# A change to a kernel

A Trainium2 kernel in raw Bass. Each change is traced through the code before it is run; then its result is given, and at the end why.

## The inputs

From the reference program:

~~~python
D_MODEL = 1024
BATCH = 1
SEQ = 256
DEPTH = 2
N_META = 16
GRID_W = 64
NORM_EPS = 1e-6
SC_WIDTH = D_MODEL // 2
SC_KERNEL = 3
GLA_HEADS = 4
GLA_DV = (D_MODEL // 2) // GLA_HEADS
GLA_DK = GLA_DV // 2
GLA_GATE_RANK = 16
GLA_GATE_TAU = 16.0
GLA_CHUNK = 64
MIX_SPLIT_SIZES = [SC_WIDTH] * 3 + [GLA_HEADS * GLA_DK] * 2 + [GLA_HEADS * GLA_DV] * 2 + [GLA_GATE_RANK] * 2
MIX_IN = sum(MIX_SPLIT_SIZES)
ATT_HEAD_DIM = 64
ATT_HEADS = D_MODEL // ATT_HEAD_DIM
ATT_KV_HEADS = 4
ATT_GROUP = ATT_HEADS // ATT_KV_HEADS
ATT_BLOCK = 128
ROPE_THETA = 10000.0
ATT_IN = ATT_HEADS * ATT_HEAD_DIM + 2 * ATT_KV_HEADS * ATT_HEAD_DIM
MOE_GROUPS = 4
MOE_EXPERTS_PER_GROUP = 8
N_EXPERTS = MOE_GROUPS * MOE_EXPERTS_PER_GROUP
MOE_TOP_K = 2
MOE_D_FF = 256
N_EVEN = (DEPTH + 1) // 2
N_ODD = DEPTH // 2
kernel_name = "hybrid_conv_gla_axialgqa_hmoe_encoder"
_drawn_inputs = setup_inputs
def setup_inputs(seed: int = 0) -> dict:
    key = jax.random.key(seed)
    ks = jax.random.split(key, 24)
    nrm = lambda k, shape, scale: jax.random.normal(k, shape, jnp.float32) * scale
    gain = lambda k, shape: 1.0 + 0.02 * jax.random.normal(k, shape, jnp.float32)
    D = D_MODEL
    return {
        "x": nrm(ks[0], (BATCH, SEQ, D), 1.0),
        "meta_tokens": nrm(ks[1], (N_META, D), 1.0),
        "norm_mix": gain(ks[2], (DEPTH, D)),
        "norm_ffn": gain(ks[3], (DEPTH, D)),
        "norm_final": gain(ks[4], (D,)),
        "sc_w_in": nrm(ks[5], (N_EVEN, D, MIX_IN), D ** -0.5),
        "sc_conv_w": nrm(ks[6], (N_EVEN, SC_KERNEL, SC_WIDTH), SC_KERNEL ** -0.5),
        "gla_w_gate_fwd": nrm(ks[7], (N_EVEN, GLA_GATE_RANK, GLA_HEADS * GLA_DK), GLA_GATE_RANK ** -0.5),
        "gla_b_gate_fwd": nrm(ks[8], (N_EVEN, GLA_HEADS * GLA_DK), 0.1),
        "gla_w_gate_bwd": nrm(ks[9], (N_EVEN, GLA_GATE_RANK, GLA_HEADS * GLA_DK), GLA_GATE_RANK ** -0.5),
        "gla_b_gate_bwd": nrm(ks[10], (N_EVEN, GLA_HEADS * GLA_DK), 0.1),
        "gla_norm_w": gain(ks[11], (N_EVEN, GLA_DV)),
        "sc_w_out": nrm(ks[12], (N_EVEN, SC_WIDTH + GLA_HEADS * GLA_DV, D), (SC_WIDTH + GLA_HEADS * GLA_DV) ** -0.5),
        "att_w_in": nrm(ks[13], (N_ODD, D, ATT_IN), D ** -0.5),
        "att_q_norm": gain(ks[14], (N_ODD, ATT_HEAD_DIM)),
        "att_k_norm": gain(ks[15], (N_ODD, ATT_HEAD_DIM)),
        "att_w_out": nrm(ks[16], (N_ODD, ATT_HEADS * ATT_HEAD_DIM, D), (ATT_HEADS * ATT_HEAD_DIM) ** -0.5),
        "moe_w_group": nrm(ks[17], (DEPTH, D, MOE_GROUPS), D ** -0.5),
        "moe_b_group": nrm(ks[18], (DEPTH, MOE_GROUPS), 0.01),
        "moe_w_expert": nrm(ks[19], (DEPTH, D, N_EXPERTS), D ** -0.5),
        "moe_b_expert": nrm(ks[20], (DEPTH, N_EXPERTS), 0.01),
        "moe_w_gate": nrm(ks[21], (DEPTH, N_EXPERTS, D, MOE_D_FF), D ** -0.5),
        "moe_w_up": nrm(ks[22], (DEPTH, N_EXPERTS, D, MOE_D_FF), D ** -0.5),
        "moe_w_down": nrm(ks[23], (DEPTH, N_EXPERTS, MOE_D_FF, D), MOE_D_FF ** -0.5),
    }
def setup_inputs(seed=0):
    import zlib
    import numpy as np
    out = dict(_drawn_inputs(seed))
    spreads = {}
    factors = {'norm_final': 2.876,
     'att_q_norm': 5.905,
     'att_k_norm': 8.0,
     'moe_b_group': 3.386,
     'moe_b_expert': 4.371}
    for name, (base, spread) in spreads.items():
        noise = np.random.default_rng([zlib.crc32(name.encode()), seed]).standard_normal(out[name].shape)
        drawn = base * np.exp(spread * noise) if base else spread * noise
        out[name] = __import__('jax').numpy.asarray(drawn.astype(out[name].dtype))
    for name, factor in factors.items():
        out[name] = (out[name] * factor).astype(out[name].dtype)
    return out
~~~

## The kernel

This version passes the check below. Parts that the changes do not touch are left out, as marked.

~~~python
import concourse.bass as bass
from concourse import mybir
from contextlib import ExitStack
def build_program(nc: bass.Bass, A: dict, out: bass.AP):
    f32 = mybir.dt.float32
    f32r = mybir.dt.float32r
    u32 = mybir.dt.uint32
    i32 = mybir.dt.int32
    ALU = mybir.AluOpType
    ACT = mybir.ActivationFunctionType
    X = mybir.AxisListType.X
    P = 128
    SEQ, D = A["x"].shape[1], A["x"].shape[2]
    NM = A["meta_tokens"].shape[0]
    T = NM + SEQ
    KC = D // P
    TILE_AT = [0, NM, NM + P]
    TILE_N = [NM, P, P]
# ... lines 19 to 21 left out
    G, EPG, F = 4, 8, 256
# ... lines 23 to 25 left out
    NORM_TILES = [[0, 1, 2], [0, 1, 2], [0, 1, 2], [1, 2], [1, 2]]
# ... lines 27 to 29 left out
    NMIX = [len(MIX0_COLS) + 2, len(MIX1_COLS) + 2]
    UNIT = 2048
    RING = 16
    MIX_RING = 8
    MIX_BUFS = 3
    SCRATCH = 15872
    NQ = G * EPG // 4
    SLOTS = 32
    ROUNDS = -(-T // SLOTS)
# ... lines 39 to 51 left out
    with ctx:
        def sb(name, shape, dt=f32):
            return ctx.enter_context(nc.sbuf_tensor(name, shape, dt))
        made = {}
        def sem(name):
            if name not in made:
                made[name] = ctx.enter_context(nc.semaphore(name))
            return made[name]
# ... lines 60 to 62 left out
        with ExitStack() as plain:
            ring = plain.enter_context(nc.sbuf_tensor("ring", [P, RING * UNIT], f32))
            hnT = plain.enter_context(nc.sbuf_tensor("hnT", [P, KC, T], f32))
# ... lines 66 to 113 left out
        ident = consts[:, 0:128]
# ... lines 115 to 119 left out
        before = consts[:, 640:768]
# ... lines 121 to 187 left out
        B = [ctx.enter_context(nc.psum_tensor(f"bank{i}", [P, W], f32)) for i in range(8)]
# ... lines 189 to 196 left out
        def upto(n):
            return sum(len(t) for t in NORM_TILES[:n])
        HN_BEFORE = [0, 3, 6, 6, 8]
        def hnT_count(n):
            return sum(len(t) * (1 if i % 2 else 2) for i, t in enumerate(NORM_TILES[:n]) if i != 2)
        MIX_READ = [[("k", 3), ("v", 3), ("r", 3), ("ax", 4), ("ac", 4), ("ab", 4), ("out0", 3), ("out0", 6)],
                    [("kv", 3), ("q1", 2), ("q2", 2), ("out1", 2), ("out1", 4)]]
        PROJ, total = {}, 0
        for kind, count in (("g", 1), ("q", 2), ("k", 3), ("v", 3), ("r", 3), ("ax", 4), ("ac", 4), ("ab", 4),
                            ("out0", 6), ("kv", 3), ("q1", 2), ("q2", 2), ("out1", 4)):
            PROJ[kind] = total
# ... lines 208 to 214 stand in the diff
            n = mix_unit(l, 0, 0) + u
            mine = n in MIX_POOL
            return ("mix_lo_pool" if mine else "mix_lo_dve"), sum((i in MIX_POOL) == mine for i in range(n + 1))
        def low_mix(eng, ops, l, u):
            n = mix_unit(l, 0, 0) + u
            slot = u % MIX_RING
            eng.wait_ge(sem("mix_hi"), n + 1)
            ops.tensor_tensor(mix_lo[slot][:, :], slots[slot], mix_buf(u)[:, :].bitcast(f32), ALU.subtract)\
               .then_inc(sem(mix_low_done(l, u)[0]), 1)
        def wait_mix_read(eng, l, b):
            kind, count = MIX_READ[l][b]
            eng.wait_ge(sem("proj_ps"), PROJ[kind] + count)
# ... lines 227 to 233 stand in the diff
            sp.dma_start(h[:, 2, :], A["x"][0, P:2 * P, :]).then_inc(sem("h_in"), 16)
            sp.dma_start(h[0:NM, 0, :], A["meta_tokens"]).then_inc(sem("h_in"), 16)
            sp.dma_start(gain[:, :], A["norm_mix"][0:1, :].broadcast_to([P, D])).then_inc(sem("gain0_in"), 16)
# ... lines 237 to 248 left out
            def unit(l, i):
                kind, e, half = UNITS[i]
                dst = slots[RING_ORDER[l][i % RING]]
                if kind == "gu":
                    gu = dst.rearrange("p (u c n) -> p u c n", u=2, c=4)
                    for u, name in enumerate(("moe_w_gate", "moe_w_up")):
# ... lines 255 to 259 left out
            def first_units0():
# ... lines 261 to 271 left out
                for i in range(4, 8):
                    if i % 2 == 0:
                        wait_mix_read(sp, 0, NMIX[0] - 2 + (i - 4) // 2)
                    unit(0, i)
            def first_units1():
# ... lines 277 to 284 left out
                    unit(1, i)
                for i in range(12, 16):
                    if i % 2 == 0:
# ... lines 288 to 294 stand in the diff
                for half in range(2):
                    mix_block(0, b, half)
            def rest_of_units(l):
# ... lines 298 to 302 left out
                more = sp.value_load(more_rounds[0:1, l:l + 1], min_val=0, max_val=ROUNDS - 1)
                with sp.If(more > 0):
                    with sp.Fori(0, more) as r:
# ... lines 306 to 311 left out
                return more
            first_units0()
            more0 = rest_of_units(0)
            for b in range(NMIX[1]):
# ... lines 316 to 323 left out
            for i in range(2):
                sp.wait_ge(sem("hn_ready"), HN_BEFORE[4] + i + 1)
# ... lines 326 to 328 left out
        def _(pool):
# ... lines 330 to 337 left out
            pool.dma_start(wgate[2 * RANK:2 * RANK + 1, 0:256], A["gla_b_gate_fwd"]).then_inc(sem("gla_params_in"), 16)
            pool.dma_start(wgate[2 * RANK:2 * RANK + 1, 256:512], A["gla_b_gate_bwd"]).then_inc(sem("gla_params_in"), 16)
            pool.dma_start(gla_gain[:, :], A["gla_norm_w"].broadcast_to([P, DV])).then_inc(sem("gla_params_in"), 16)
# ... lines 341 to 347 stand in the diff
                low_mix(pool, nc.gpsimd, 0, u)
                if u == 12:
                    low_mix(pool, nc.gpsimd, 0, 13)
# ... lines 351 to 360 left out
            for n in (1, 3, 4):
                src = {1: A["norm_ffn"][0:1, :], 3: A["norm_ffn"][1:2, :], 4: A["norm_final"].rearrange("(a n) -> a n", a=1)}[n]
                pool.wait_ge(sem("hn_ready"), HN_BEFORE[n])
                pool.dma_start(gain[:, :], src.broadcast_to([P, D])).then_inc(sem("gain_in"), 16)
                if n == 3:
                    low_mix(pool, nc.gpsimd, 1, 0)
                    low_mix(pool, nc.gpsimd, 1, 1)
                    pool.memset(pTm[:, :, :], 0.0).then_inc(sem("pool_step"), 1)
                    pool.memset(vm[:, :, :].rearrange("p a b -> p (a b)"), 0.0).then_inc(sem("pool_step"), 1)
                    low_mix(pool, nc.gpsimd, 1, 2)
                    pool.wait_ge(sem("kv_raw"), 3)
                    pool.dma_start(vm[32:32 + NM, 1, :], vm[0:NM, 0, :]).then_inc(sem("vm_in"), 16)
        def wait_h(eng, n, i, steps):
            tiles = len(NORM_TILES[n - 1]) if n else 3
# ... lines 375 to 378 left out
            else:
                eng.wait_ge(sem(f"h_added{n // 2 - 1}"), steps * NQ * 2 * tiles + (NQ - 1) * 2 * tiles + tiles + i + 1)
        def wait_hnT(eng, n):
            eng.wait_ge(sem("hnT_act"), hnT_count(n + 1))
            eng.wait_ge(sem("hnT_dve"), hnT_count(n + 1))
        @block.scalar
        def _(act):
            link = chain(act, "act_chain")
            def norm(n, steps=None):
                tiles = NORM_TILES[n]
                act.wait_ge(sem("clear"), 1)
                link(nc.scalar.activation(junk[:, 0:3], stats[:, n, 1, :], ACT.Sqrt))
                def root(i):
                    t = tiles[i]
                    m = TILE_N[t]
                    act.wait_ge(sem("norm_var"), upto(n) + i + 1)
# ... lines 395 to 403 stand in the diff
                    nc.scalar.activation(hn[0:m, t, :], h[0:m, t, :], ACT.Square,
# ... lines 405 to 418 stand in the diff
                    if i >= 1:
                        root(i - 1)
                root(len(tiles) - 1)
            def transposes_out(n):
                for i, t in enumerate(NORM_TILES[n]):
                    m = TILE_N[t]
                    for half in range(2):
                        act.wait_ge(sem("hnT_ps"), 2 * (HN_BEFORE[n] + i) + half + 1)
                        nc.scalar.activation(hnT_hi[:, 4 * half:4 * half + 4, TILE_AT[t]:TILE_AT[t] + m],
                                             B[half][:, :].rearrange("p (c n) -> p c n", c=4)[:, :, 0:m], ACT.Copy).then_inc(sem("hnT_act"), 1)
            def round_mix(l, b, half):
                u = 2 * b + half
                at = [x % MIX_RING for x in range(2 * NMIX[0])] if l else []
                at += [x % MIX_RING for x in range(u + 1)]
                act.wait_ge(sem(f"mix_w{at[-1]}"), 16 * at.count(at[-1]))
                if u >= MIX_BUFS:
                    b0, half0 = (u - MIX_BUFS) // 2, (u - MIX_BUFS) % 2
                    if half0 == 0:
                        act.wait_ge(sem("mix_used"), l * NMIX[0] + b0 + 1)
                    else:
# ... lines 439 to 446 stand in the diff
            act.wait_ge(sem("proj_ps"), PROJ["g"] + 1)
            nc.scalar.activation(gT[0:2 * RANK, :], B[2][0:2 * RANK, 0:T], ACT.Copy).then_inc(sem("g_ev"), 1)
            for m in range(2):
                act.wait_ge(sem("proj_ps"), PROJ["q"] + m + 1)
                nc.scalar.activation(qT[:, m, :], B[3 + m][:, 0:T], ACT.Copy, scale=DK ** -0.5).then_inc(sem("q_ev"), 1)
# ... lines 452 to 463 left out
            for t in range(3):
# ... lines 465 to 468 left out
                nc.scalar.activation(v[0:n, t, :], B[3 + t][0:n, :], ACT.Copy).then_inc(sem("v_ev"), 1)
            round_mix(0, 3, 0)
            for m in range(2):
                act.wait_ge(sem("kT_ps"), m + 1)
                nc.scalar.activation(kT[:, m, :], B[6 + m][:, 0:T], ACT.Copy).then_inc(sem("kT_ev"), 1)
# ... lines 474 to 480 left out
            for m in range(4):
# ... lines 482 to 485 left out
                nc.scalar.activation(z[:, m, 1:T + 1], B[6 + m % 2][:, 0:T], ACT.Copy).then_inc(sem("ax_ev"), 1)
# ... lines 487 to 500 left out
            nc.scalar.activation(hnT_hi[:, 0:4, :], ya[:, :, :], ACT.Copy).then_inc(sem("feat_hi"), 1)
# ... lines 502 to 513 left out
            def ybT_high(i, t):
                n = TILE_N[t]
                act.wait_ge(sem("ybT_ps"), i + 1)
                nc.scalar.activation(hnT_hi[:, 4:8, TILE_AT[t]:TILE_AT[t] + n],
                                     B[OUT_BANK[i]][:, :].rearrange("p (c n) -> p c n", c=4)[:, :, 0:n], ACT.Copy).then_inc(sem("feat_hi"), 1)
# ... lines 519 to 526 left out
            def moe(l):
                n = 1 + 2 * l
                norm(n)
                tiles = NORM_TILES[n]
                a, b = tiles[0], tiles[-1] + 1
                act.wait_ge(sem("logitsT_ps"), l + 1)
                nc.scalar.activation(logitsT[64:100, TILE_AT[a]:T], B[6][64:100, TILE_AT[a]:T], ACT.Copy).then_inc(sem("logitsT2"), 1)
# ... lines 534 to 537 left out
                def x_out(base, p):
                    for k in (0, 2):
                        act.wait_ge(sem(f"x_ps{l}"), 2 * base + 4 * p + k + 1)
                        nc.scalar.activation(xT[:, 2 * k:2 * k + 2, :], B[0][:, :].rearrange("p (c n) -> p c n", c=2), ACT.Copy).then_inc(sem(f"x_act{l}"), 1)
                def one_round(base):
                    x_out(base, 0)
                    for q in range(NQ):
                        act.wait_ge(sem(f"stage_done{l}"), 3 * base + 3 * q + 2)
                        nc.scalar.activation(act_g, B[2][:, 0:F], ACT.Silu).then_inc(sem(f"silu{l}"), 1)
                        act.wait_ge(sem(f"heT_ps{l}"), base + q + 1)
                        nc.scalar.activation(heT[:, :, :], B[3][:, 0:2 * P].rearrange("p (c n) -> p c n", c=2), ACT.Copy).then_inc(sem(f"heT{l}"), 1)
                        if q % 2 and q + 1 < NQ:
                            x_out(base, q // 2 + 1)
                        act.wait_ge(sem(f"stage_done{l}"), 3 * base + 3 * q + 3)
                        nc.scalar.activation(y[:, 0, :], B[5][:, :], ACT.Copy).then_inc(sem(f"y_act{l}"), 1)
                one_round(0)
                act.wait_ge(sem("rounds_known"), l + 1)
                more = act.value_load(more_rounds[0:1, l:l + 1], min_val=0, max_val=ROUNDS - 1)
# ... lines 556 to 577 left out
            def q_squares(n, i):
# ... lines 579 to 583 left out
                at = 16 + 16 * n + 8 * i
                head_root(4 + 2 * n + i, at, at + 8)
            def k_squares(nth, t):
# ... lines 587 to 591 left out
                if t:
                    nc.scalar.activation(vs[:, t, :], bank[:, 256:512], ACT.Copy, scale=stats[:, 2, 3, t:t + 1]).then_inc(sem("kv_raw"), 1)
                else:
                    act.wait_ge(sem("pool_step"), 5)
                    nc.scalar.activation(vm[0:n, 0, :], bank[0:n, 256:512], ACT.Copy, scale=stats[0:n, 2, 3, 0:1]).then_inc(sem("kv_raw"), 1)
# ... lines 597 to 600 left out
            nc.scalar.activation(parts, B[4][:, :], ACT.Copy).then_inc(sem("parts"), 1)
# ... lines 602 to 613 left out
            nc.scalar.activation(kT1[:, 0:2, NM:T], B[2][:, :].rearrange("p (a n) -> p a n", a=2), ACT.Copy).then_inc(sem("kT1_ev"), 1)
            act.wait_ge(sem("kT_ps"), 2 + 3)
            nc.scalar.activation(kT1[:, :, 0:NM], B[5][:, 0:KVH * NM].rearrange("p (a n) -> p a n", a=KVH), ACT.Copy).then_inc(sem("kT1_ev"), 1)
            def qT_out(n):
                act.wait_ge(sem("qT_ps"), 2 * n + 1)
                nc.scalar.activation(qT1[:, 4 * n:4 * n + 4, 0:P], B[[0, 4][n]][:, :].rearrange("p (c n) -> p c n", c=4), ACT.Copy).then_inc(sem("qT_act"), 1)
            qT_out(0)
            def exps(p):
                for i in range(2):
                    for o in range(2):
                        at = 16 + 16 * (p // 4) + 8 * i + 2 * (p % 4) + o
# ... lines 625 to 629 left out
                        nc.scalar.activation(probs[:, 4 * (p % 2) + 2 * i + o, :], B[2 * i + o][:, 0:T], ACT.Exp,
                                             bias=att_max[:, k:k + 1], scale=hstat[:, 3, at:at + 1],
                                             accum_out=att_sum[:, k:k + 1]).then_inc(sem("p_exp"), 1)
            def pT_out(p):
                if p >= 2:
                    act.wait_ge(sem("oT_ps"), p - 1)
                for o in range(2):
                    act.wait_ge(sem("pT_ps"), 3 * p + o + 1)
                    nc.scalar.activation(pT[:, 2 * (p % 2) + o, :], B[4 + o][:, :], ACT.Copy).then_inc(sem("pT_ev"), 1)
            def oT_high(p):
                act.wait_ge(sem("oT_ps"), p + 1)
                nc.scalar.activation(hnT_hi[:, p, 0:2 * P], B[7][:, 0:2 * P], ACT.Copy).then_inc(sem("feat_hi"), 1)
# ... lines 642 to 658 left out
        def _(dve):
            link = chain(dve, "dve_chain")
            def mean_square(n, i):
                t = NORM_TILES[n][i]
                m = TILE_N[t]
# ... lines 664 to 674 stand in the diff
                    dve.wait_ge(sem("gain0_in"), 16)
                nc.vector.scalar_tensor_tensor(hn[0:m, t, :], h[0:m, t, :], stats[0:m, n, 3, t:t + 1], gain[0:m, :],
                                               ALU.mult, ALU.mult).then_inc(sem("hn_ready"), 1)
            def norm_tile(n, i):
                mean_square(n, i)
                scale_tile(n, i)
            def norm(n):
                tiles = len(NORM_TILES[n])
                mean_square(n, 0)
                for i in range(tiles):
                    if i + 1 < tiles:
                        mean_square(n, i + 1)
                    scale_tile(n, i)
            def transposes_out(n):
                for i, t in enumerate(NORM_TILES[n]):
                    m = TILE_N[t]
                    for half in range(2):
                        part = slice(4 * half, 4 * half + 4)
                        dve.wait_ge(sem("hnT_act"), hnT_count(n) + 2 * i + half + 1)
                        nc.vector.tensor_tensor(hnT_lo[:, part, TILE_AT[t]:TILE_AT[t] + m],
                                                B[half][:, :].rearrange("p (c n) -> p c n", c=4)[:, :, 0:m],
                                                hnT_hi[:, part, TILE_AT[t]:TILE_AT[t] + m].bitcast(f32), ALU.subtract).then_inc(sem("hnT_dve"), 1)
            def turned(n, i):
# ... lines 698 to 705 stand in the diff
            norm(0)
            dve.wait_ge(sem("w_g_in"), 16)
# ... lines 708 to 713 stand in the diff
                if t == 2:
                    low_mix(dve, nc.vector, 0, 3)
                dve.wait_ge(sem("proj_ps"), PROJ["k"] + t + 1)
                nc.vector.tensor_copy(ktok[0:n, t, :], B[5 + t][0:n, 0:256]).then_inc(sem("k_ev"), 1)
# ... lines 718 to 722 left out
            low_mix(dve, nc.vector, 0, 5)
            dve.wait_ge(sem("gla_params_in"), 128)
            for t in range(3):
                n = TILE_N[t]
                if t == 2:
                    low_mix(dve, nc.vector, 0, 7)
# ... lines 729 to 731 left out
            low_mix(dve, nc.vector, 0, 9)
# ... lines 733 to 748 left out
            for m in range(4):
                if m == 3:
                    low_mix(dve, nc.vector, 0, 11)
# ... lines 752 to 805 left out
            def ybT_low(i, t):
                n = TILE_N[t]
                dve.wait_ge(sem("feat_hi"), 1 + i + 1)
                at = slice(TILE_AT[t], TILE_AT[t] + n)
                nc.vector.tensor_tensor(hnT_lo[:, 4:8, at], B[OUT_BANK[i]][:, :].rearrange("p (c n) -> p c n", c=4)[:, :, 0:n],
                                        hnT_hi[:, 4:8, at].bitcast(f32), ALU.subtract).then_inc(sem("ybT_ev"), 1)
# ... lines 812 to 821 left out
            nc.vector.tensor_tensor(fold[:, :], ident[:, 0:36], ident[:, 64:100], ALU.add).then_inc(sem("w_route"), 1)
# ... lines 823 to 826 left out
            for half in range(2):
                for t in range(3):
                    n = TILE_N[t]
                    k = 3 * half + t
                    if k == 2:
                        low_mix(dve, nc.vector, 0, 15)
# ... lines 833 to 837 left out
            def moe(l):
                n = 1 + 2 * l
                tiles = NORM_TILES[n]
# ... lines 841 to 854 stand in the diff
                    last = nc.vector.scalar_tensor_tensor(logits[:, t, :], B[4][:, 36 * t:36 * t + 36], stats[:, n, 3, t:t + 1], b_route[:, l, :], ALU.mult, ALU.add)
                link(last)
                link(nc.vector.tensor_copy(padded[:, a:b, 0:G], logits[:, a:b, 0:G]))
                for t in tiles:
                    last = nc.vector.max(top_g[:, t, :], padded[:, t, :])
                link(last)
                nc.vector.tensor_tensor(expg[:, a:b, :], logits[:, a:b, 0:G], top_g[:, a:b, 0:1].to_broadcast([P, NT, G]),
                                        ALU.subtract).then_inc(sem("gl_shift"), 1)
                for t in tiles:
# ... lines 864 to 867 left out
                link(nc.vector.tensor_tensor(onehot[:, a:b, :], iota[:, 0:G].unsqueeze(1).to_broadcast([P, NT, G]),
                                             gidx.unsqueeze(2).to_broadcast([P, NT, G]), ALU.is_equal))
                link(nc.vector.tensor_scalar(onehot[:, a:b, :], onehot[:, a:b, :], -1.0, 1.0e30, ALU.add, ALU.mult))
                link(nc.vector.tensor_tensor(esel[:, a:b, :, :], logits[:, a:b, G:36].rearrange("p t (g e) -> p t g e", g=G),
                                             onehot[:, a:b, :].unsqueeze(3).to_broadcast([P, NT, G, EPG]), ALU.add))
                flat = esel[:, :, :, :].rearrange("p t g e -> p t (g e)")
                for t in tiles:
                    last = nc.vector.max(top_e[:, t, :], flat[:, t, :])
                link(last)
                for t in tiles:
# ... lines 878 to 880 left out
                iota32 = iota[:, 0:G * EPG].unsqueeze(1).to_broadcast([P, NT, G * EPG])
                for k, dst in ((0, pick0), (1, pick1)):
                    last = nc.vector.tensor_tensor(dst[:, a:b, :], iota32, rstat[:, 1 + k, a:b].unsqueeze(2).to_broadcast([P, NT, G * EPG]), ALU.is_equal)
                link(last)
# ... lines 885 to 890 stand in the diff
                                                    ALU.add, ALU.mult))
                slot_no = iota[:, 1:SLOTS + 1].unsqueeze(1).unsqueeze(1).to_broadcast([P, NT, 8, SLOTS])
                def select(p):
                    nc.vector.tensor_tensor(sel[:, a:b, :, :], slot_no, key[:, a:b, 8 * p:8 * p + 8].unsqueeze(3).to_broadcast([P, NT, 8, SLOTS]),
                                            ALU.is_equal).then_inc(sem(f"sel{l}"), 1)
                def weigh(pairs, p):
                    dve.wait_ge(sem(f"sel{l}"), pairs + p + 1)
                    nc.vector.tensor_tensor(selg[:, a:b, :, :], sel[:, a:b, :, :], gates[:, a:b, 8 * p:8 * p + 8].unsqueeze(3).to_broadcast([P, NT, 8, SLOTS]),
# ... lines 899 to 913 left out
                for k, dst in ((0, pick0), (1, pick1)):
                    last = nc.vector.tensor_tensor(dst[:, a:b, :], dst[:, a:b, :], rstat[:, 6 + k, a:b].unsqueeze(2).to_broadcast([P, NT, G * EPG]), ALU.mult)
                link(last)
                link(nc.vector.tensor_tensor(gates[:, a:b, :], pick0[:, a:b, :], pick1[:, a:b, :], ALU.add))
                if l == 0:
                    link(nc.vector.tensor_tensor(sum4[:, :], ident[:, 0:NM], ident[:, 32:32 + NM], ALU.add))
                    for j in (2, 3):
                        last = nc.vector.tensor_tensor(sum4[:, :], sum4[:, :], ident[:, 32 * j:32 * j + NM], ALU.add)
                        link(last) if j == 2 else last.then_inc(sem("w_route"), 1)
                nadd = 2 * NT
# ... lines 924 to 934 left out
                def one_round(base, pairs):
                    x_out(base, 0)
                    weigh(pairs, 0)
                    dve.wait_ge(sem(f"selg{l}"), pairs + 1)
                    select(1)
                    for q in range(NQ):
                        dve.wait_ge(sem(f"silu{l}"), base + q + 1)
                        nc.vector.tensor_tensor(he, act_g, B[2][:, F:2 * F], ALU.mult).then_inc(sem(f"he{l}"), 1)
                        if q:
                            add_tokens(base, q - 1)
                        if q % 2 and q + 1 < NQ:
                            x_out(base, q // 2 + 1)
                        dve.wait_ge(sem(f"selgT_ps{l}"), base + q + 1)
                        nc.vector.tensor_copy(selgT[:, TILE_AT[a]:T], B[4][:, TILE_AT[a]:T]).then_inc(sem(f"selgT{l}"), 1)
                        if q % 2 and q + 1 < NQ:
                            weigh(pairs, q // 2 + 1)
                            if q + 3 < NQ:
                                dve.wait_ge(sem(f"selg{l}"), pairs + q // 2 + 2)
                                select(q // 2 + 2)
                        dve.wait_ge(sem(f"stage_done{l}"), 3 * base + 3 * q + 3)
                        nc.vector.tensor_copy(y[:, 1, :], B[6][:, :]).then_inc(sem(f"y_dve{l}"), 1)
                    add_tokens(base, NQ - 1)
                one_round(0, 0)
                dve.wait_ge(sem("rounds_known"), l + 1)
                more = dve.value_load(more_rounds[0:1, l:l + 1], min_val=0, max_val=ROUNDS - 1)
                with dve.If(more > 0):
                    with dve.Fori(0, more) as r:
                        dve.wait_ge(sem(f"sel{l}"), (r + 1) * (NQ // 2))
# ... lines 963 to 993 left out
            def head_stats(sq, first, nth, t):
                n = TILE_N[t]
                at = slice(first, first + sq.shape[1])
                link(nc.vector.tensor_reduce(hstat[0:n, 0, at], sq[0:n], X, ALU.add))
                nc.vector.tensor_scalar(hstat[0:n, 1, at], hstat[0:n, 0, at], 1.0 / HD, eps_var[0:n, t:t + 1], ALU.mult, ALU.add).then_inc(sem("head_var"), 1)
# ... lines 999 to 1023 left out
            def query_scale(n):
                at = slice(16 + 16 * n, 32 + 16 * n)
# ... lines 1026 to 1048 left out
            def maxima(p):
                for i in range(2):
# ... lines 1051 to 1055 left out
                    at = 16 + 16 * (p // 4) + 8 * i + 2 * (p % 4)
                    k = 4 * p + 2 * i
                    nc.vector.tensor_tensor(att_max[:, k:k + 2], att_rcp[:, k:k + 2], hstat[:, 3, at:at + 2], ALU.mult).then_inc(sem("s_max"), 1)
# ... lines 1059 to 1106 left out
        def _(pe):
            mm = nc.tensor.matmul
            def transposes(n):
                for i, t in enumerate(NORM_TILES[n]):
                    m = TILE_N[t]
                    pe.wait_ge(sem("hn_ready"), HN_BEFORE[n] + i + 1)
                    if i == 0:
                        pe.wait_ge(sem("ident_in"), 16)
                    for half in range(2):
                        if i and n % 2:
                            pe.wait_ge(sem(f"hnT_{('act', 'dve')[half]}"), hnT_count(n) + i)
                        elif i:
                            pe.wait_ge(sem("hnT_dve"), hnT_count(n) + 2 * i - 1 + half)
                        for c in range(4):
                            last = nc.tensor.transpose(B[half][:, c * P:c * P + m], hn[0:m, t, 4 * half + c:D:KC], ident[0:m, 0:m])
                        last.then_inc(sem("hnT_ps"), 1)
# ... lines 1123 to 1155 left out
            def token_major(w, t, lo, hi, bank, rows=None, closing=False, at=None):
                n = rows or TILE_N[t]
                at = TILE_AT[t] if at is None else at
# ... lines 1159 to 1166 left out
            for t in range(3):
                n = TILE_N[t]
                mm(B[t][0:n, :], gT[:, TILE_AT[t]:TILE_AT[t] + n], wgate[:, :], start=True, stop=True).then_inc(sem("la_ps"), 1)
# ... lines 1170 to 1224 left out
            def scores(i, t):
                n = TILE_N[t]
                at = TILE_AT[t]
# ... lines 1228 to 1234 left out
            def outputs(i, t):
                n = TILE_N[t]
                at = TILE_AT[t]
# ... lines 1238 to 1249 left out
                for hd in range(HEADS):
# ... lines 1251 to 1253 left out
                    for j, (tt, p0, cn) in enumerate(CHUNKS):
                        if tt != t:
                            continue
                        for d, prev in ((0, j - 1), (1, 3 - j)):
                            if 0 <= prev <= 3:
                                last = mm(o[p0:p0 + cn, m * DV:(m + 1) * DV], E[rows, 2 * d + m, at + p0:at + p0 + cn],
                                          state[rows, 4 * d + prev, m, :], start=False, stop=True, skip_group_check=True)
                last.then_inc(sem("o_ps"), 1)
            def yb_transposes(i, t):
                n = TILE_N[t]
                pe.wait_ge(sem("yb_ready"), 4 * i + 4)
                for hd in range(HEADS):
                    last = nc.tensor.transpose(B[OUT_BANK[i]][:, hd * P:hd * P + n], yb[0:n, t, hd * P:(hd + 1) * P], ident[0:n, 0:n])
# ... lines 1267 to 1289 left out
            def moe(l):
                n = 1 + 2 * l
                tiles = NORM_TILES[n]
                a, b = tiles[0], tiles[-1] + 1
                NT = b - a
                NT = b - a
                def turn(i):
# ... lines 1297 to 1308 stand in the diff
                    at = slice(TILE_AT[t], TILE_AT[t] + TILE_N[t])
                    pe.wait_ge(sem("hnT_act"), hnT_count(n) + i + 1)
                    pe.wait_ge(sem("hnT_dve"), hnT_count(n) + i + 1)
                    for c in range(0, KC, 2):
# ... lines 1313 to 1325 stand in the diff
                    cols = slice(TILE_AT[t], TILE_AT[t] + P)
                    last = mm(B[4][:, 36 * t:36 * t + 36], logitsT[0:100, cols], fold[0:100, :], start=True, stop=True)
                last.then_inc(sem("logits_ps"), 1)
                pe.wait_ge(sem("chosen"), l + 1)
                for t in tiles:
# ... lines 1331 to 1334 left out
                for s in tiles:
# ... lines 1336 to 1338 left out
                nadd = 2 * NT
# ... lines 1340 to 1343 left out
                def gate_up(r, q, halves=(0, 1)):
                    for half in halves:
                        if q % 2 == 0:
                            pe.wait_ge(sem(f"x_act{l}"), r * NQ + q + half + 1)
                            pe.wait_ge(sem(f"x_dve{l}"), r * NQ + q + half + 1)
                        w = [unit.rearrange("p (u c n) -> p u c n", u=2, c=4) for unit in arrived(r, 3 * q + half)]
                        for cc in range(4):
                            c = 4 * half + cc
                            for j in range(4):
                                at = slice(SLOTS * j, SLOTS * j + SLOTS)
                                mine = slice(q % 2 * P + SLOTS * j, q % 2 * P + SLOTS * j + SLOTS)
                                last = mm(B[2][at, :], xT[:, c, mine], w[j][:, :, cc, :], start=(c == 0), stop=(c == KC - 1))
                        last.then_inc(sem(f"stage_done{l}"), 1)
                def he_transposes(r, q):
                    pe.wait_ge(sem(f"he{l}"), r * NQ + q + 1)
                    for c in range(2):
                        last = nc.tensor.transpose(B[3][:, c * P:(c + 1) * P], he[:, c:F:2], ident)
                    last.then_inc(sem(f"heT_ps{l}"), 1)
                def down(r, q):
                    pe.wait_ge(sem(f"heT{l}"), r * NQ + q + 1)
                    w = arrived(r, 3 * q + 2)
                    for half in range(2):
                        for c in range(2):
                            for j in range(4):
                                at = slice(SLOTS * j, SLOTS * j + SLOTS)
                                last = mm(B[5 + half][at, :], heT[:, c, at], w[j][:, c * D + half * W:c * D + half * W + W], start=(c == 0), stop=(c == 1))
                    last.then_inc(sem(f"stage_done{l}"), 1)
                def gather(r, p, banks=(0, 1, 2, 3)):
                    pe.wait_ge(sem(f"sel{l}"), r * (NQ // 2) + p + 1)
                    for k in banks:
                        if k >= 2:
                            pe.wait_ge(sem(f"x_{('act', 'dve')[k % 2]}{l}"), r * NQ + 2 * p + 1)
                        for cc in range(2):
                            c = 2 * k + cc
                            for t in tiles:
                                picks = sel[:, t, :, :].rearrange("p j s -> p (j s)")
                                last = mm(B[k % 2][:, 2 * P * cc:2 * P * cc + 2 * P], hn[:, t, c:D:KC], picks, start=(t == a), stop=(t == b - 1))
                        last.then_inc(sem(f"x_ps{l}"), 1)
                def transpose_weights(r, q):
                    pe.wait_ge(sem(f"selg{l}"), r * (NQ // 2) + q // 2 + 1)
                    if q:
                        pe.wait_ge(sem(f"h_added{l}"), (r * NQ + q) * nadd)
                    for t in tiles[::-1]:
                        m = TILE_N[t]
                        last = nc.tensor.transpose(B[4][:, TILE_AT[t]:TILE_AT[t] + m], selg[0:m, t, q % 2 * 4:q % 2 * 4 + 4, :].rearrange("p j s -> p (j s)"), ident[0:m, 0:m])
                    last.then_inc(sem(f"selgT_ps{l}"), 1)
                def scatter(r, q):
                    pe.wait_ge(sem(f"selgT{l}"), r * NQ + q + 1)
                    for k in range(nadd):
                        half, t = k // NT, tiles[k % NT]
                        m = TILE_N[t]
                        if k == 0:
                            pe.wait_ge(sem(f"y_act{l}"), r * NQ + q + 1)
                        if k == NT:
                            pe.wait_ge(sem(f"y_dve{l}"), r * NQ + q + 1)
# ... lines 1399 to 1429 stand in the diff
            for c in range(KC):
                nc.tensor.transpose(B[c // 2][:, 2 * P * (c % 2):2 * P * (c % 2) + P], h[:, 1, c:D:KC], ident)
            for c in range(KC):
                nc.tensor.transpose(B[6][:, NM * c:NM * c + NM], h[0:NM, 0, c:D:KC], ident[0:NM, 0:NM])
            wait_h(pe, 2, 2, steps)
            for c in range(KC):
                last = nc.tensor.transpose(B[c // 2][:, 2 * P * (c % 2) + P:2 * P * (c % 2) + 2 * P], h[:, 2, c:D:KC], ident)
# ... lines 1437 to 1439 left out
            for c in range(KC):
                pe.wait_ge(sem("featT_lo"), c + 1)
                for t in (1, 2):
                    last = split_product(B[[5, 7][t - 1]][:, :], features(c, TILE_AT[t], TILE_AT[t] + P), w(c, 0, W), c == 0, c == KC - 1)
# ... lines 1444 to 1462 left out
            for x in range(2):
                for hv in (2 * x, 2 * x + 1):
                    for t in (1, 2):
                        last = nc.tensor.transpose(B[2 + x][:, 2 * P * (hv % 2) + P * (t - 1):2 * P * (hv % 2) + P * t], ks2[:, t, hv, :], ident)
# ... lines 1467 to 1574 left out
~~~

## The check

Each version is built for the chip and then run in the instruction-level simulator with its race detector on. The run must end, and the outputs must be finite and agree with the reference within bounds. A version can fail by a data race, a semaphore race, a deadlock, NaN or inf, wrong values, a read of memory that it has not written, or a refusal by the build. The simulator fills memory that was never written with NaN and refuses most reads of bytes that still belong to an earlier tile.

## Change 1, to the kernel above

~~~diff
--- before.py
+++ after.py
@@ -208,7 +208,7 @@
             total += count
         def mix_unit(l, b, half):
             return 2 * (l * NMIX[0] + b) + half
-        MIX_POOL = [mix_unit(0, 0, 0) + u for u in range(2 * NMIX[0]) if u % 2 == 0 or u == 13] + [mix_unit(1, 0, 0) + u for u in range(3)]
+        MIX_POOL = [mix_unit(0, 0, 0) + u for u in range(2 * NMIX[0]) if u % 2 == 0 and u or u == 13] + [mix_unit(1, 0, 0) + u for u in range(3)]
         def mix_buf(u):
             return mix_hi[2 - u % MIX_BUFS]
         def mix_low_done(l, u):
@@ -227,7 +227,11 @@
         def score_place(i, hd):
             return B[2 + hd][:, 0:2 * P] if i < 2 else B[2 + hd % 2][:, 2 * P * (hd // 2):2 * P * (hd // 2) + 2 * P]
         OUT_BANK = [6, 0, 4]
-        TURN_BANK = [[(0, 1), (2, 3), (0, 1)], [(4, 5), (0, 1)]]
+        TURN_BANK = [[(4, 4), (2, 3), (0, 1)], [(4, 5), (0, 1)]]
+        def turn_place(n, i, half):
+            m = TILE_N[NORM_TILES[n][i]]
+            at = 4 * m * half if m < P else 0
+            return B[TURN_BANK[n // 2][i][half]][:, at:at + 4 * m].rearrange("p (c n) -> p c n", c=4)
         @block.sync
         def _(sp):
             sp.dma_start(h[:, 1, :], A["x"][0, 0:P, :]).then_inc(sem("h_in"), 16)
@@ -288,7 +292,7 @@
                         wait_mix_read(sp, 1, NMIX[1] - 2 + (i - 12) // 2)
                     unit(1, i)
             for b in range(NMIX[0]):
-                if b == 1:
+                if b == 2:
                     sp.dma_start(consts[:, P:], A["consts"][:, P:]).then_inc(sem("consts_in"), 16)
                 if 2 * b >= MIX_RING:
                     wait_mix_read(sp, 0, b - MIX_RING // 2)
@@ -341,7 +345,7 @@
             with nc.allow_non_contiguous_dma("1536 single elements, once"):
                 for t in range(3):
                     pool.dma_start(conv_w[:, t, :], A["sc_conv_w"][0, t, :].rearrange("(c p) -> p c", p=P)).then_inc(sem("gla_params_in"), 16)
-            for u in range(0, 2 * NMIX[0], 2):
+            for u in range(2, 2 * NMIX[0], 2):
                 if u == 2 * NMIX[0] - 4:
                     pool.wait_ge(sem("feat_hi"), 1)
                     nc.gpsimd.tensor_tensor(hnT_lo[:, 0:4, :], ya[:, :, :], hnT_hi[:, 0:4, :].bitcast(f32), ALU.subtract).then_inc(sem("pool_step"), 1)
@@ -395,9 +399,8 @@
                     nc.scalar.activation(stats[0:m, n, 2, t:t + 1], stats[0:m, n, 1, t:t + 1], ACT.Sqrt).then_inc(sem("norm_std"), 1)
                 def turned(i, t):
                     m = TILE_N[t]
-                    act.wait_ge(sem("hnT_ps"), 2 * (HN_BEFORE[n] + i) + 1)
-                    nc.scalar.activation(hnT[:, 0:4, TILE_AT[t]:TILE_AT[t] + m],
-                                         B[TURN_BANK[n // 2][i][0]][:, :].rearrange("p (c n) -> p c n", c=4)[:, :, 0:m], ACT.Copy).then_inc(sem("hnT_act"), 1)
+                    act.wait_ge(sem("hnT_ps"), 2 * (HN_BEFORE[n] + i) + (1 if t else 2))
+                    nc.scalar.activation(hnT[:, 0:4, TILE_AT[t]:TILE_AT[t] + m], turn_place(n, i, 0), ACT.Copy).then_inc(sem("hnT_act"), 1)
                 def squares(i, t):
                     wait_h(act, n, i, steps)
                     m = TILE_N[t]
@@ -405,14 +408,17 @@
                                          accum_out=stats[0:m, n, 0, t:t + 1]).then_inc(sem("norm_ss"), 1)
                 if n % 2:
                     last = len(tiles) - 1
-                    for i, t in enumerate(tiles):
-                        squares(i, t)
-                        if i == last:
-                            turned(last - 1, tiles[last - 1])
-                            turned(last, t)
+                    for i in range(last):
+                        squares(i, tiles[i])
                         root(i)
-                        if i < last - 1:
-                            turned(i, t)
+                    for i in range(last):
+                        turned(i, tiles[i])
+                        if i == 0 and last == 2:
+                            squares(last, tiles[last])
+                    turned(last, tiles[last])
+                    if last == 1:
+                        squares(last, tiles[last])
+                    root(last)
                     return
                 for i, t in enumerate(tiles):
                     squares(i, t)
@@ -439,8 +445,8 @@
                         wait_mix_read(act, l, b0)
                 nc.scalar.activation(mix_buf(u)[:, :], slots[at[-1]], ACT.Copy).then_inc(sem("mix_hi"), 1)
             norm(0)
+            transposes_out(0)
             round_mix(0, 0, 0)
-            transposes_out(0)
             round_mix(0, 0, 1)
             round_mix(0, 1, 0)
             act.wait_ge(sem("pool_step"), 2)
@@ -664,11 +670,16 @@
                 dve.wait_ge(sem("norm_ss"), upto(n) + i + 1)
                 nc.vector.tensor_scalar(stats[0:m, n, 1, t:t + 1], stats[0:m, n, 0, t:t + 1], 1.0 / D, EPS, ALU.mult, ALU.add)\
                   .then_inc(sem("norm_var"), 1)
-            def scale_tile(n, i):
+            def invert_root(n, i):
                 t = NORM_TILES[n][i]
                 m = TILE_N[t]
                 dve.wait_ge(sem("norm_std"), upto(n) + i + 1)
                 link(nc.vector.reciprocal(stats[0:m, n, 3, t:t + 1], stats[0:m, n, 2, t:t + 1]))
+            def scale_tile(n, i, inverted=False):
+                t = NORM_TILES[n][i]
+                m = TILE_N[t]
+                if not inverted:
+                    invert_root(n, i)
                 if i == 0 and n:
                     dve.wait_ge(sem("gain_in"), {1: 16, 3: 32, 4: 48}[n])
                 elif i == 0:
@@ -698,8 +709,7 @@
                 t = NORM_TILES[n][i]
                 m = TILE_N[t]
                 dve.wait_ge(sem("hnT_ps"), 2 * (HN_BEFORE[n] + i) + 2)
-                nc.vector.tensor_copy(hnT[:, 4:8, TILE_AT[t]:TILE_AT[t] + m],
-                                      B[TURN_BANK[n // 2][i][1]][:, :].rearrange("p (c n) -> p c n", c=4)[:, :, 0:m]).then_inc(sem("hnT_dve"), 1)
+                nc.vector.tensor_copy(hnT[:, 4:8, TILE_AT[t]:TILE_AT[t] + m], turn_place(n, i, 1)).then_inc(sem("hnT_dve"), 1)
             link(nc.vector.memset(hn[:, 0, :], 0.0))
             nc.vector.memset(stats[:, :, :, :].rearrange("p a b c -> p (a b c)"), 1.0).then_inc(sem("clear"), 1)
             nc.vector.memset(z[:, :, :].rearrange("p a b -> p (a b)"), 0.0).then_inc(sem("clear"), 1)
@@ -708,6 +718,7 @@
             link(nc.vector.tensor_copy(w_g_hi[:, :, :], w_g_in))
             nc.vector.tensor_tensor(w_g_lo[:, :, :], w_g_in, w_g_hi[:, :, :].bitcast(f32), ALU.subtract).then_inc(sem("clear"), 1)
             transposes_out(0)
+            low_mix(dve, nc.vector, 0, 0)
             low_mix(dve, nc.vector, 0, 1)
             for t in range(3):
                 n = TILE_N[t]
@@ -841,14 +852,13 @@
                 a, b = tiles[0], tiles[-1] + 1
                 NT = b - a
                 nc.vector.memset(logitsT[32:64, :], 0.0).then_inc(sem("logitsT_clear"), 1)
-                for i in range(NT - 1):
+                for i in range(NT):
                     turned(n, i)
-                mean_square(n, NT - 1)
-                turned(n, NT - 1)
-                scale_tile(n, NT - 1)
                 dve.wait_ge(sem("logitsT_ps"), l + 1)
                 dve.wait_ge(sem("logitsT_clear"), l + 1)
                 nc.vector.tensor_copy(logitsT[0:36, TILE_AT[a]:T], B[6][0:36, TILE_AT[a]:T]).then_inc(sem("logitsT"), 1)
+                mean_square(n, NT - 1)
+                invert_root(n, NT - 1)
                 link(nc.vector.memset(padded[:, :, :].rearrange("p a b -> p (a b)"), -3.0e38))
                 dve.wait_ge(sem("logits_ps"), l + 1)
                 for t in tiles:
@@ -885,6 +895,7 @@
                 nc.vector.tensor_tensor(chosen[:, a:b, :], pick0[:, a:b, :], pick1[:, a:b, :], ALU.add).then_inc(sem("chosen"), 1)
                 nc.vector.tensor_tensor(rstat[:, 3, a:b].unsqueeze(2), top_e[:, a:b, 1:2], top_e[:, a:b, 0:1],
                                         ALU.subtract).then_inc(sem("top_diff"), 1)
+                scale_tile(n, NT - 1, inverted=True)
                 dve.wait_ge(sem("chosen"), l + 1)
                 dve.wait_ge(sem("rank_ps"), l + 1)
                 link(nc.vector.scalar_tensor_tensor(key[:, a:b, :], B[7][:, 0:96].rearrange("p (t e) -> p t e", t=3)[:, a:b, :], 1.0, chosen[:, a:b, :],
@@ -1297,12 +1308,9 @@
                     t = tiles[i]
                     m = TILE_N[t]
                     wait_h(pe, n, i, None)
-                    if i == 2:
-                        pe.wait_ge(sem("hnT_act"), hnT_count(n) + 1)
-                        pe.wait_ge(sem("hnT_dve"), hnT_count(n) + 1)
                     for half in range(2):
                         for c in range(4):
-                            last = nc.tensor.transpose(B[TURN_BANK[l][i][half]][:, c * P:c * P + m], h[0:m, t, 4 * half + c:D:KC], ident[0:m, 0:m])
+                            last = nc.tensor.transpose(turn_place(n, i, half)[:, c, :], h[0:m, t, 4 * half + c:D:KC], ident[0:m, 0:m])
                         last.then_inc(sem("hnT_ps"), 1)
                 def route(i):
                     t = tiles[i]
@@ -1313,13 +1321,12 @@
                         mm(B[6][0:36, at], w_route[l][:, c, :], hnT[:, c, at], start=(c == 0), stop=(c == KC - 2))
                         last = mm(B[6][64:100, at], w_route[l][:, c + 1, :], hnT[:, c + 1, at], start=(c == 0), stop=(c == KC - 2))
                     return last
-                for i in range(NT - 1):
+                for i in range(NT):
                     turn(i)
                 pe.wait_ge(sem("w_route"), 3)
-                for i in range(NT - 1):
-                    route(i)
-                turn(NT - 1)
-                route(NT - 1).then_inc(sem("logitsT_ps"), 1)
+                for i in range(NT):
+                    last = route(i)
+                last.then_inc(sem("logitsT_ps"), 1)
                 pe.wait_ge(sem("logitsT"), l + 1)
                 pe.wait_ge(sem("logitsT2"), l + 1)
                 for t in tiles:
@@ -1399,31 +1406,37 @@
                         if k >= 2:
                             pe.wait_ge(sem(f"h_added{l}"), (r * NQ + q) * nadd + k - 1)
                         mm(B[[7, 4][k % 2]][0:m, :], selgT[:, TILE_AT[t]:TILE_AT[t] + m], y[:, half, :], start=True, stop=True).then_inc(sem(f"sc_ps{l}"), 1)
-                def one_round(r):
+                def all_but_last(r):
                     gather(r, 0, (0, 1))
                     gate_up(r, 0, (0,))
                     gather(r, 0, (2, 3))
                     gate_up(r, 0, (1,))
-                    for q in range(NQ):
+                    for q in range(NQ - 1):
                         if q:
                             gate_up(r, q)
-                        if 0 < q < NQ - 1:
                             scatter(r, q - 1)
                         he_transposes(r, q)
-                        if q % 2 and q + 1 < NQ:
+                        if q % 2:
                             gather(r, q // 2 + 1)
-                        if q == NQ - 1:
-                            scatter(r, q - 1)
                         transpose_weights(r, q)
                         down(r, q)
-                    scatter(r, NQ - 1)
-                one_round(0)
+                def last_quad(r):
+                    q = NQ - 1
+                    gate_up(r, q)
+                    he_transposes(r, q)
+                    scatter(r, q - 1)
+                    transpose_weights(r, q)
+                    down(r, q)
+                    scatter(r, q)
+                all_but_last(0)
                 pe.wait_ge(sem("rounds_known"), l + 1)
                 more = pe.value_load(more_rounds[0:1, l:l + 1], min_val=0, max_val=ROUNDS - 1)
                 with pe.If(more > 0):
                     with pe.Fori(0, more) as r:
+                        last_quad(r)
                         pe.wait_ge(sem(f"h_added{l}"), (r + 1) * NQ * nadd)
-                        one_round(r + 1)
+                        all_but_last(r + 1)
+                last_quad(more)
                 return more
             steps = moe(0)
             wait_h(pe, 2, 1, steps)
~~~

### Trace

1. The hunks, in order.
   - `MIX_POOL` drops u=0, so its low part moves to `mix_lo_dve`.
   - `TURN_BANK` puts both halves of tile 0 (first layer) in bank 4. `turn_place` is new.
   - The `consts[:, P:]` DMA moves from b=1 to b=2.
   - The Pool loop starts at 2.
   - Scalar `turned` and the odd `norm` are reordered. `transposes_out(0)` comes before `round_mix(0, 0, 0)`.
   - Vector `scale_tile` is split into `invert_root` and the scaling. `turned` uses `turn_place`, and `low_mix(…, 0, 0)` is added.
   - In Vector `moe`, the last tile's statistics come after the `logitsT` copy, and its scaling comes after `top_diff`.
   - In PE `moe`, all turns precede all routes, and the reuse wait for i=2 is gone.
   - PE rounds split into `all_but_last` and `last_quad`.

2. `MIX_POOL`. Does `u % 2 == 0 and u or u == 13` parse safely? It reads as `(even and u) or u == 13`: u=0 gives False, 2..14 even and 13 give True. `MIX_READ[0]` has 8 entries, so there are 16 units. Pool now does 2,4,…,12,13,14. Vector shows 0,1,3,5,7,9,11,15. `mix_low_done` counts by ownership: u=0 → `mix_lo_dve` 1, u=1 → 2, u=3 → 3; u=2 → `mix_lo_pool` 1. In layer 1, units 16–18 stay on Pool. Each counter grows in the order its engine issues, so the numbers agree.

3. Could the new `low_mix(dve, …, 0, 0)` block a cycle? It waits `mix_hi >= 1`. Scalar gives that after its own `transposes_out(0)`, which waits `hnT_ps`; PE `transposes` for later tiles waits `hnT_dve`. Vector's `transposes_out(0)` stands before the new call, so the chain runs out first. Scalar's u=2 needs no buffer back (`MIX_BUFS = 3`). Its u=3 waits `mix_used` 1, fed by the product on units 0 and 1, which Vector has already prepared. No cycle.

4. Constants DMA: at b=2, `2 * b >= MIX_RING` is 4 >= 8, so no wait stands in front of it. Readers of `consts_in` are in omitted lines, and the count stays 16.

5. `turn_place` shapes. For m=16, half 0 is columns 0:64 and half 1 is 64:128, viewed `(c n)` with n=16; `[:, c, :]` is [128,16], matching the transpose of `h[0:16, 0, …]`. For m=128 it is 0:512. Nothing accumulates, so each transpose clearing the bank's bits costs no data, as the Trainium skill's PSUM page allows for packed transposes.

6. Bank 4 shared by two halves: can Scalar read half 0 while PE still writes half 1? HN_BEFORE[1]=3. Scalar waits 2·3 + `(1 if t else 2)` = 8 for t=0, which is both halves. Tiles 1 and 2 use separate banks and wait for 9 and 11. Vector waits 8, 10, 12. PE against reader is therefore ordered.

7. Can Scalar and Vector read bank 4 together? Both are released by `hnT_ps` 8, over disjoint columns but the same quadrants. The Trainium skill's PSUM page says that two engines reading one bank and quadrant at once also collide on hardware. Between the two reads no semaphore is printed. Scalar issues its read directly after `root(1)`. If Vector has scaled tile 1 before entering `moe`, it needs `norm_std` from that root and spends a 1024-element pass over `hn` first, so the accesses would be apart in time, but that call is in omitted lines. These are reads of different bytes, so no value depends on their order. This stays a possible bank conflict, not a byte race.

8. Is bank 4 free when `turn(0)` writes it? `wait_h(pe, 1, 0, None)` covers tile 0's additions. The banks of the out-projection products for tiles 1 and 2 are in omitted lines, so no fault is shown. Banks 0,1 for tile 2 were formerly written at tile 0, so they were already free by then; the removed waits guarded only tile 0's use of them, which is gone. Later writers of bank 4 (`logits`) wait `logitsT` and `logitsT2`, which follow both engines' `turned`.

9. Odd `norm` on Scalar, n=1 (last=2): squares 0, root 0, squares 1, root 1, turned 0, squares 2, turned 1, turned 2, root 2. Root 2 waits `norm_var` from `mean_square(n, 2)`, which Vector does after the `logitsT` copy. That needs `logitsT_ps`, all three routes, and `hnT_act` +3: all before root 2. Vector's `mean_square` needs `norm_ss` of squares 2, already issued. n=3 (last=1): squares 0, root 0, turned 0, turned 1, squares 1, root 1; the same chain holds. `hnT_act` increments stay in tile order, one each, matching `route`'s `+ i + 1`.

10. Does the logits scaling have its reciprocal? `invert_root(n, NT - 1)` links the `stats[…,3,t]` write before the `scalar_tensor_tensor` reading it. Partitions 16+ of tile 0 keep the 1.0 memset.

11. Late `scale_tile(n, NT - 1, inverted=True)`: with i = NT-1 it skips both gain waits, which belong to i=0 earlier. Pool overwrites `gain` only after `hn_ready` 6 or 8, which includes this instruction. PE `gather` reads `hn` after `sel`, raised by a later Vector instruction; the skill's PSUM page calls that queue strict FIFO, and the linked `key` instruction stands between them. Scalar's Square into `hn` tile 2 precedes through `norm_ss`, `norm_var`, `norm_std`.

12. PE routes: each tile's bank 6 group closes before the next starts, with rows 0:36 and 64:100 in different quadrants. The last of `route(NT-1)` raises `logitsT_ps` once, as before. `w_route` 3 is waited later than before, hence no new cycle.

13. PE rounds with NQ=8. `all_but_last` runs q=0..6: scatter q-1 for q>=1, gathers 1,2,3 at q=1,3,5. `last_quad` does gate_up 7, transposes, scatter 6, weights 7, down 7, scatter 7. Joined, that is the old instruction order. With more=0: first part, then `last_quad(0)`. With more=1: part(0), last(0), wait `h_added` 8·nadd, part(1), last(1). Waits use `r * NQ + …`, linear in a register, as the loop already did with `r + 1`; `more` is loaded outside the If and already multiplied as `steps`.

14. Does moving the `rounds_known` wait before `last_quad` deadlock? Its producer is in omitted lines. Scalar and Vector wait for it only after their first round, and that round can finish only when PE does its quad 7. The printed lines show no producer depending on quad 7, and the count comes from routing.

15. Weighing: counters, orders and round splitting all close. The riskiest new access is bank 4 shared between halves; `(1 if t else 2)` closes writer against reader, leaving only a read beside a read. The omitted bank list is the second risk. The forecast is a pass, with a bank conflict as the likeliest alternative.

Verdict before the run: it passes the check (chance of passing: 66 in 100).

### Result

The version failed with a data race.

~~~text
PsumBankConflict: PSUM bank conflict (core 0): Activation READ(bank4) and the earlier DVE READ(bank4) both use PSUM bank 4, partitions 0-31, and nothing orders them: the earlier instruction is DVE instruction #156 and engine Activation is only synchronized with DVE instructions through #151.
Prior Instruction I-2249 : DVE TensorCopy wait:S[hnT_ps]>=8 out=[dt.float32@hnT_set+1088:[[2176, 128], [272, 4], [1, 16]]] in=[dt.float32@bank4_set+64:[[512, 128], [1, 64]]]  update:S[hnT_dve]++1
Current Instruction I-1266 : ACT Activation wait:S[hnT_ps]>=8 out=[dt.float32@hnT_set:[[2176, 128], [272, 4], [1, 16]]] in=[dt.float32@bank4_set:[[512, 128], [1, 64]], 0, 1, 0] func=ActivationFunctionType.Copy  update:S[hnT_act]++1
~~~

## Trying a fix

Step 7 found this: I-2249 is Vector's half-1 copy and I-1266 Scalar's half-0 copy of tile 0, both released at `hnT_ps` 8 and meeting in bank 4 through `(4, 4)`. Scalar's read must follow Vector's; `hnT_dve` 7 marks that copy complete.

~~~diff
--- before.py
+++ after.py
@@ -401,4 +401,6 @@
                     m = TILE_N[t]
                     act.wait_ge(sem("hnT_ps"), 2 * (HN_BEFORE[n] + i) + (1 if t else 2))
+                    if t == 0:
+                        act.wait_ge(sem("hnT_dve"), hnT_count(n) + 1)
                     nc.scalar.activation(hnT[:, 0:4, TILE_AT[t]:TILE_AT[t] + m], turn_place(n, i, 0), ACT.Copy).then_inc(sem("hnT_act"), 1)
                 def squares(i, t):
~~~

`hnT_count(1)` is 6, so Scalar waits for count 7, raised by Vector's tile 0 copy. In the failing run that copy came before Scalar's, so it did not need it: no cycle is expected. Later tiles and layer 1 use separate banks per half. The remaining risk is a second fault behind this one, in the late scaling or the split rounds, which rest partly on left-out lines. Chance of passing: 80 in 100.

The patched version passed the check.

The pass confirms that the wait orders the two reads and closes no cycle; the patched version was not run on a chip. The patch cures the fault and keeps both halves in one bank. It gives up the overlap of the two tile 0 reads in layer 0: Scalar's later turns now queue behind Vector's copy. The try's "must follow" is too strong, since either order of the two reads would do: a wait for `hnT_act` in Vector's `turned` of tile 0 would be another place to mend, which was not run.

## Why change 1 failed

The deciding rule is in the message and in the Trainium skill's PSUM page alike: two engines on one bank and quadrant conflict when nothing orders them, reads against reads included, whichever bytes they touch. Before the change the entry for tile 0 was `(0, 1)`, one bank per reader, so the two evacuations needed no order between them.

On a chip, overlapping reads raise `PSUM_COLLISION` and mostly return wrong data, and in the failing version nothing prevents the overlap; whether these two would overlap is not run.

The trace in hindsight. Step 7 found the exact pair and the missing semaphore, cited the collision rule, and then dropped it with "This stays a possible bank conflict, not a byte race". It assumed that a time gap or different bytes could excuse unordered accesses. Its clause "so no value depends on their order" is also false for a chip, where colliding reads mostly return wrong data. The check runs with a race detector, which reported this PSUM bank conflict as a data race and judges by order.

The two equal waits for `hnT_ps` 8 in step 6, with no semaphore printed between the reads, were enough to forecast the fault. The time argument was also unproven: it has Scalar reading first, while the message lists the DVE read as the earlier one. Step 15's "only a read beside a read" contradicts the rule step 7 had cited, and `(1 if t else 2)` orders Scalar's read after PE's writes, never against Vector's read.

Step 8's open concern about earlier users of bank 4 is not borne out: the patched version still turns tile 0 into bank 4, and the check passed.

To carry over. When a change puts two outputs into one PSUM bank and two engines evacuate them from the same quadrant, check that semaphores, directly or through a chain, order the two reads against each other, since unordered reads of disjoint columns in one bank and quadrant still conflict. A wait of each reader for the writer does not order the readers against each other.
